# A change to a kernel

A Trainium2 kernel in raw Bass. Each change is traced through the code before it is run; then its result is given, and at the end why.

## The inputs

From the reference program:

~~~python
D_MODEL = 1024
BATCH = 1
SEQ = 512
DEPTH = 2
N_EVEN = (DEPTH + 1) // 2
N_ODD = DEPTH // 2
MIX_WIDTH = D_MODEL
EPS = 1e-6
HG_DIM = 128
HG_WIDTH = MIX_WIDTH // 2
HG_HEADS = HG_WIDTH // HG_DIM
DA_HEAD_DIM = 64
DA_V_DIM = 2 * DA_HEAD_DIM
DA_WIDTH = MIX_WIDTH - HG_WIDTH
DA_HEADS = DA_WIDTH // DA_V_DIM
DA_QK_WIDTH = DA_HEADS * 2 * DA_HEAD_DIM
Q_BLOCK = 128
GLA_HEADS = 4
GLA_DK = MIX_WIDTH // 2 // GLA_HEADS
GLA_DV = MIX_WIDTH // GLA_HEADS
GLA_GATE_RANK = 16
GLA_TAU = 16.0
CHUNK = 64
N_GROUPS = 4
EXPERTS_PER_GROUP = 4
N_EXPERTS = N_GROUPS * EXPERTS_PER_GROUP
TOP_K = 2
D_EXPERT = D_MODEL // 2
EVEN_SIZES = (HG_WIDTH, HG_WIDTH, HG_WIDTH, HG_WIDTH, DA_QK_WIDTH, DA_QK_WIDTH, DA_WIDTH)
EVEN_IN = 3584
ODD_SIZES = (GLA_HEADS * GLA_DK, GLA_HEADS * GLA_DK, GLA_HEADS * GLA_DV, MIX_WIDTH, GLA_GATE_RANK)
ODD_IN = 3088
kernel_name = 'hybrid_hgrn2_diffattn_gla_hmoe'
~~~

The reference program's inputs, by name, type and shape:

~~~text
x: float32 [1, 512, 1024]
attn_norm: float32 [2, 1024]
ffn_norm: float32 [2, 1024]
even_w_in: float32 [1, 1024, 3584]
even_w_out: float32 [1, 1024, 1024]
hg_lb_logits: float32 [1, 512]
hg_o_norm: float32 [1, 128]
da_q_norm: float32 [1, 64]
da_k_norm: float32 [1, 64]
da_lambda: float32 [1, 4, 64]
da_subln: float32 [1, 128]
odd_w_in: float32 [1, 1024, 3088]
gla_w_alpha: float32 [1, 16, 512]
gla_b_alpha: float32 [1, 512]
gla_o_norm: float32 [1, 256]
odd_w_out: float32 [1, 1024, 1024]
moe_w_group: float32 [2, 1024, 4]
moe_b_group: float32 [2, 4]
moe_w_router: float32 [2, 4, 1024, 4]
moe_b_router: float32 [2, 4, 4]
moe_w_gate: float32 [2, 16, 1024, 512]
moe_w_up: float32 [2, 16, 1024, 512]
moe_w_down: float32 [2, 16, 512, 1024]
~~~

## The kernel

This version passes the check below. Parts that the changes do not touch are left out, as marked.

~~~python
from contextlib import ExitStack
import concourse.bass as bass
from concourse import mybir
F32 = mybir.dt.float32
F32R = mybir.dt.float32r
I32 = mybir.dt.int32
U8 = mybir.dt.uint8
ALU = mybir.AluOpType
ACT = mybir.ActivationFunctionType
AX = mybir.AxisListType.X
P = 128
EPS = 1e-6
NEG = -1e30
class PsumBanks:
# ... lines 15 to 17 left out
        self.last = [None] * 8
        self.uses = {}
    def plan(self, key, banks):
        s = banks[0]
        before = sorted({self.last[b] for b in banks if self.last[b] is not None})
        self.count[s] += 1
        self.uses[key] = (s, self.count[s], before)
        for b in banks:
            self.last[b] = (s, self.count[s])
# ... lines 27 to 35 left out
    def acquire_in_loop(self, pe, key, i):
        s, n, _ = self.uses[key]
        pe.wait_ge(self.free[s], i + (n - 1))
    def wait_full(self, eng, key, i=0):
        s, n, _ = self.uses[key]
        eng.wait_ge(self.full[s], i + n)
    def filled(self, key):
        return self.full[self.uses[key][0]]
    def freed(self, key):
        return self.free[self.uses[key][0]]
class Chain:
    def __init__(self, eng, sem):
        self.eng, self.sem, self.n, self.i, self.per = eng, sem, 0, None, 0
# ... lines 49 to 61 left out
def build(nc, t):
    x_in = t["x"]
    B, T, D = x_in.shape
    NT = T // P
# ... lines 66 to 68 left out
    NH = 4
    DK = P
    DVS = (t["hg_o_norm"].shape[1], t["gla_o_norm"].shape[1])
    DA_D = t["da_q_norm"].shape[1]
    RANK = t["gla_w_alpha"].shape[1]
    NG, EPG = t["moe_w_group"].shape[2], t["moe_w_router"].shape[3]
    NE = NG * EPG
    NR = NG + NE
    DE = t["moe_w_gate"].shape[3]
    CAP = 96
    NX = (2 * T - 1) // CAP
    NB = NE + NX
    NBC = 32
    FULLS = T // CAP
    GC = 512
# ... lines 84 to 90 stand in the diff
    ODD = [("q", 0), ("k", 1), ("v", 2), ("v2", 3), ("g", 4), ("g2", 5)]
    MIX = [EVEN, ODD]
# ... lines 93 to 117 stand in the diff
                steps.append(("out", l, i))
            if 0 <= i - 1 < NT:
                steps.append(("oT", l, i - 1))
            if 0 <= i - 2 < NT:
                steps.append(("wo", l, 0, i - 2))
        for i in range(NT + 3):
            if i < NT:
                steps.append(("wo", l, 1, i))
# ... lines 126 to 132 left out
    def norm_steps(n):
        steps = []
# ... lines 135 to 143 left out
    NBK = [NH * dv // GC for dv in DVS]
    ctx = ExitStack()
    with ctx:
        base = nc.sbuf_base
        base += -base % 64
        cursor = [base]
        def at(name, shape, dt, offset):
            return nc.alloc_sbuf_tensor_at(name, shape, dt, offset=offset)
# ... lines 152 to 156 left out
        def sb(name, shape, dt=F32):
            o = cursor[0]
            cursor[0] += size_of(shape, dt)
            return at(name, shape, dt, o)
        def sem(name):
            return ctx.enter_context(nc.semaphore(name))
# ... lines 163 to 165 left out
        etmp = sb("exp_tmp", [P, 2, GC])
        ident = sb("ident", [P, P])
        masks = sb("level_masks", [P, LEVELS + 1, P], U8)
# ... lines 169 to 171 left out
        reset = sb("scan_reset", [P, T], U8)
# ... lines 173 to 177 left out
        lb = sb("lower_bound", [P, 4 * NH])
# ... lines 179 to 182 left out
        lamv = sb("lambda_vecs", [P, 4 * DA_D])
        lam = sb("lambda", [P, 4])
        balpha = sb("b_alpha", [P, NH])
        walpha = sb("w_alpha", [P, NH * DK])
# ... lines 187 to 192 stand in the diff
        el = sb("exp_last", [P, NH, NT])
        mx = sb("score_max", [P, 2, 2])
# ... lines 195 to 198 left out
        arena = cursor[0]
        h = sb("h", [P, NT, D])
# ... lines 201 to 209 stand in the diff
        S_at = cursor[0]
        S0 = sb("S0", [P, 2, NH, DVS[0]])
        stag = sb("da_stage", [P, 2, GC])
        assert cursor[0] <= nc.sbuf_usable_end
        dq_at = S_at - 2 * NH * T * 4
# ... lines 215 to 220 stand in the diff
        wgt = at("wgt", [P, 2, T], F32, w_at + 4 * T * 4)
        wgtT = at("wgtT", [P, 2, T], F32, w_at + 6 * T * 4)
        cursor[0] = arena + 2 * NT * D * 4
# ... lines 224 to 239 left out
        for name, shape in dict(
            L=[NT, NR], gmax=[NT], cand=[NT, NG], m=[NT], ohg=[NT, NG], eg=[NT, NG], gsum=[NT], sel=[NT, EPG, NG],
            xl=[NT, EPG], m1=[NT], oh1=[NT, EPG], xl2=[NT, EPG], m2=[NT], oh2=[NT, EPG], e2=[NT], den=[NT],
            wt=[2, NT], OH=[2, NT, NE], M=[NT, NE], R=[NT, NE], N=[NE], nx=[NE], off=[NE], q=[NT, NE], j=[NT, NE],
            b=[NT, NE], tA=[NT, NE], bc=[2, NT], jc=[2, NT], sl=[2, NT], ein=[16, NE], ein2=[16, NE], eidf=[16],
        ).items():
# ... lines 246 to 258 left out
        PS = ctx.enter_context(nc.psum_tensor("PS", [P, 8, GC], F32))
        hbuf = [nc.dram_tensor(f"h_rows{l}", (T, D), F32).ap() for l in range(NL)]
        ybuf = [nc.dram_tensor(f"y_rows{l}", (NB * CAP, D), F32).ap() for l in range(NL)]
        bk = PsumBanks([sem(f"bank{b}_full") for b in range(8)], [sem(f"bank{b}_free") for b in range(8)])
# ... lines 263 to 270 left out
        v_step, a_step = sem("vector_step"), sem("scalar_step")
        sq_done, mean_ready, root_ready = sem("sq_done"), sem("mean_square_ready"), sem("root_ready")
# ... lines 273 to 285 stand in the diff
        lam_s, lam_e = sem("lambda_sums"), sem("lambda_exps")
        h_stored = sem("h_stored")
# ... lines 288 to 298 left out
        ov_gathered = [sem(f"further_gathered{l}") for l in range(NL)]
        ov_pe = [sem(f"further_by_tensor{l}") for l in range(NL)]
# ... lines 301 to 320 stand in the diff
                    reader[first_group[l] + [k for k, _ in MIX[l]].index(s[2])] = s
                    if s[2] not in ("dq", "dk"):
                        qkv_no[s] = len(qkv_no) + 1
# ... lines 324 to 331 stand in the diff
                elif kind == "out":
                    if s[2] < NT - 1:
                        bk.plan(("dS", l, s[2]), [4, 5][:NBK[l]])
                    bk.plan(s, [6, 7][:NBK[l]])
                elif kind == "da":
                    i = s[2]
                    if i < NT * NH:
                        bk.plan(("score", i), [4, 5] if i % 2 == 0 else [2, 3])
# ... lines 340 to 357 left out
        def bank(key):
            return PS[:, bk.uses[key][0], :]
        def expert_loop(eng, body, link=None):
# ... lines 361 to 387 left out
            return SPLITS * ((3 * NE - 2) * l + pos - 2) + part + 1
        def parts(l, p0, par, part):
# ... lines 390 to 395 stand in the diff
            def place_free(n, b=0):
                if n - 3 in reader:
# ... lines 398 to 401 left out
            def cols(w, c):
# ... lines 403 to 407 left out
            for l in range(NL):
# ... lines 409 to 416 left out
                def load(name, e, dst, done):
                    src = t["moe_w_" + name][l, bass.ds(e, 1)].rearrange("a (k p) n -> p (a k) n", p=P)
                    if name == "down":
                        dst = dst.rearrange("p (k c) n -> p k (c n)", c=2)
                    sp.dma_start(dst, src).then_inc(done, 16)
# ... lines 422 to 478 left out
        def _(pool):
            pool.memset(ident[:], 0.0).then_inc(consts, 1)
# ... lines 481 to 510 left out
            roots = [0]
            def power(dst):
                roots[0] += 1
                pool.wait_ge(mean_ready, roots[0])
                pool.tensor_tensor(dst, dst, neghalf[:, 0:dst.shape[-1]], ALU.pow).then_inc(root_ready, 1)
            for l in range(NL):
                for s in STEPS[l]:
# ... lines 518 to 524 stand in the diff
                    for part in range(SPLITS):
                        pool.wait_ge(w_hi, high_count(l, pos, part))
                        w, hi, lo = parts(l, pos, 0, part)
                        pool.tensor_tensor(lo, w, hi.bitcast(F32), ALU.subtract).then_inc(w_lo_first, 1)
# ... lines 529 to 544 left out
                    gather_outputs(l, NE)
        @block.scalar
# ... lines 547 to 560 stand in the diff
                if n:
                    sc.wait_ge(h_ready, NT * n)
                w = t["attn_norm"] if n % 2 == 0 else t["ffn_norm"]
                param(normw[:], w[n // 2:n // 2 + 1, :].broadcast_to([P, D]), nw_loaded)
# ... lines 565 to 572 left out
            def row_stat(n, i):
                if etmp_uses[0]:
                    sc.wait_ge(etmp_free, etmp_uses[0])
                act_(etmp[:].rearrange("p a b -> p (a b)"), x[:, i], ACT.Square,
                     accum_out=xss[:, i:i + 1]).then_inc(sq_done, 1)
                sc.wait_ge(sq_done, NT * n + i + 1)
            def head_norm(key, dv):
# ... lines 580 to 583 left out
                act_(etmp[:, 0:nbk], z, ACT.Square).then_inc(e_ready, 1)
# ... lines 585 to 592 left out
            for l in range(NL):
                for s in STEPS[l]:
                    kind = s[0]
                    if kind == "x":
                        _, n, i = s
# ... lines 598 to 602 left out
                    elif kind in ("hT", "oT"):
# ... lines 604 to 609 left out
                        sc.sem_inc(bk.freed(key), 1)
                        if kind == "hT" and i == NT - 1:
                            if s[1] + 1 < 2 * NL:
                                load_norm(s[1] + 1)
                            if s[1] == 0:
                                sc.wait_ge(lam_s, 1)
                                act_(lam[:, 0:2], lam[:, 2:4], ACT.Exp).then_inc(lam_e, 1)
                                param(balpha[:], t["gla_b_alpha"][0].rearrange("(h p) -> p h", p=P), par2)
                                param(walpha[0:RANK, :], t["gla_w_alpha"][0], par2)
                                param(wa[:], t["odd_w_in"][0][:, NH * 2 * DK + 2 * D:].rearrange(
                                    "(k p) n -> p k n", p=P), par2)
                            if s[1] == 2:
# ... lines 622 to 633 stand in the diff
                        z = bank(s)
                        if what in ("dq", "dk"):
                            take_etmp()
                            act_(etmp[:, 0], z, ACT.Square).then_inc(e_ready, 1)
                        else:
                            if what == "f":
                                link(act_(C[:, u], z, ACT.Sigmoid))
                                link(act_(K[:, u], z, ACT.Sigmoid, scale=-1.0))
                            elif what == "q" and l == 0:
                                link(act_(Q[:, u], z, ACT.Silu))
                            elif what in ("g", "g2"):
                                c0 = GC if what == "g2" else 0
                                link(act_(G[:, u, c0:c0 + GC], z, ACT.Silu))
                            elif what == "v":
                                link(act_(h[:, u, 0:GC], z, ACT.Copy))
# ... lines 649 to 655 stand in the diff
                        what, u = s[2:]
                        bk.wait_full(sc, s)
                        dst, w = (dqT, dqw) if what == "dq" else (dkT, dkw)
                        link(act_(dst[:, :, u * P:(u + 1) * P], bank(s).rearrange("p (h n) -> p h n", h=NH),
# ... lines 660 to 687 stand in the diff
                        head_norm(s, DVS[l])
# ... lines 689 to 692 left out
                    elif kind == "da":
                        i = s[2]
                        j = i - 2
                        if 0 <= j < NT * NH:
# ... lines 697 to 701 left out
                            sc.sem_inc(bk.freed(key), 1)
                        if i < NT * NH:
# ... lines 704 to 708 left out
                            for c in range(2):
                                link(act_(prob[:, i % 2, c, 0:n], PS[:, s0 + c, 0:n], ACT.Exp, scale=DASCALE,
                                          bias=nb[:, i % 2, c:c + 1], accum_out=sm[:, i % 2, c:c + 1]))
                            sc.sem_inc(p_ready, 1)
                            sc.sem_inc(bk.freed(("score", i)), 1)
# ... lines 714 to 716 left out
                def high(p0, b=0, par=0):
                    wait_loaded(sc, l, p0, b, par)
                    for part in range(SPLITS):
                        w, hi, _ = parts(l, p0, par, part)
                        act_(hi, w, ACT.Copy).then_inc(w_hi, 1)
# ... lines 722 to 724 left out
                act_(rt["eg"][:], rt["eg"][:], ACT.Exp).then_inc(r_eg, 1)
                sc.wait_ge(r_x2, l + 1)
                act_(rt["e2"][:], rt["e2"][:], ACT.Exp).then_inc(r_e2, 1)
                def rows_T(b, par):
                    key = ("xgT", l)
                    bk.wait_full(sc, key, b)
                    act_(xgTh[:, par].rearrange("p (g k) n -> p g (k n)", g=2), PS[:, 4:6, 0:4 * CAP], ACT.Copy).then_inc(xgTh_ready, 1)
                def silu(b):
# ... lines 733 to 737 left out
                    sc.sem_inc(bk.freed(("gate", l)), 1)
                def block_act(b, par):
                    is_int = isinstance(b, int)
                    last = is_int and b == NE - 1
# ... lines 742 to 763 left out
                    sc.sem_inc(bk.freed(key), 1)
# ... lines 765 to 774 left out
                with sc.If(more > 0):
                    with sc.Fori(0, NX) as b:
# ... lines 777 to 782 left out
                        act_(ex[0:CAP], PS[0:CAP, 0, :], ACT.Silu).then_inc(ov_act[l], 1)
# ... lines 784 to 795 left out
        def _(pe):
            pe.wait_ge(consts, 11)
            n_st = 0
            for l in range(NL):
# ... lines 800 to 802 left out
                for s in STEPS[l]:
                    kind = s[0]
                    if kind in ("hT", "oT"):
# ... lines 806 to 812 left out
                        for g in range(2):
                            k = (*s, g)
                            bk.acquire(pe, k)
                            for c in range(4):
                                d = (4 * g + c) * P
                                ins = pe.transpose(bank(k)[:, c * P:(c + 1) * P], src[:, i, d:d + P], ident[:])
                            ins.then_inc(bk.filled(k), 1)
                    elif kind == "alpha":
# ... lines 821 to 824 left out
                        bk.acquire(pe, s)
# ... lines 826 to 831 stand in the diff
                            bk.acquire(pe, key)
                            pe.matmul(bank(key), walpha[0:RANK, u * P:(u + 1) * P], aT[0:RANK, :], start=True,
                                      stop=True).then_inc(bk.filled(key), 1)
                    elif kind in ("proj", "half"):
                        _, _, what, u = s
                        s = ("proj", *s[1:])
                        g = n_g + [k for k, _ in MIX[l]].index(what)
# ... lines 839 to 859 left out
                    elif kind == "dT":
                        n_st += 1
                        pe.wait_ge(st_ready, n_st)
                        bk.acquire(pe, s)
                        for c in range(NH):
                            ins = pe.transpose(bank(s)[:, c * P:(c + 1) * P],
# ... lines 866 to 898 stand in the diff
                            key = ("dS", l, i)
                            pe.wait_ge(keT_ready, (NT - 1) * l + i + 1)
# ... lines 901 to 907 stand in the diff
                        o_ = PS[:, 6:6 + NBK[l], :].rearrange("p a b -> p (a b)")
                        if i:
                            pe.wait_ge(S_ready, (NT - 1) * l + i)
                        for c in range(NH):
                            ins = pe.matmul(o_[:, c * dv:(c + 1) * dv], AT[:, i, c], h[:, i, c * dv:(c + 1) * dv],
# ... lines 913 to 917 left out
                    elif kind == "da":
                        i = s[2]
                        if i == 0:
                            pe.wait_ge(daT, 2 * NT)
                            pe.wait_ge(QKV_a, qkv_no[("proj", 0, "dv", 3)])
# ... lines 923 to 955 left out
                    elif kind == "wo":
                        _, _, c, i = s
# ... lines 958 to 994 left out
                for k in range(2 * NT):
# ... lines 996 to 998 left out
                    ins.then_inc(bk.filled(key) if k == 2 * NT - 1 else idx_step, 1)
# ... lines 1000 to 1037 left out
                def block_pe(b, par):
                    is_int = isinstance(b, int)
                    last = is_int and b == NE - 1
# ... lines 1041 to 1069 left out
                pe.wait_ge(bk.freed(("down", l)), bk.uses[("down", l)][1] + NE - 1)
# ... lines 1071 to 1097 left out
        @block.vector
        def _(ve):
# ... lines 1100 to 1106 stand in the diff
            def rsqrt(dst, sums, n):
                roots[0] += 1
                ts(dst, sums, 1.0 / n, EPS, ALU.mult, ALU.add).then_inc(mean_ready, 1)
                ve.wait_ge(root_ready, roots[0])
            def head_norm(key, dv, outer, dst):
                z = PS[:, bk.uses[key][0]:bk.uses[key][0] + NH * dv // GC, :].rearrange("p a b -> p (a b)")
# ... lines 1113 to 1115 left out
                ve.sem_inc(etmp_free, 1)
# ... lines 1117 to 1122 left out
                ve.sem_inc(bk.freed(key), 1)
            def constants():
                link(ve.memset(AT[:], 0.0))
                link(ve.memset(reset[:], 1.0))
                link(ve.memset(reset[:].rearrange("p (i j) -> p i j", j=P)[:, :, 0], 0.0))
                ve.wait_ge(par1, 16 * 8)
                link(tt(lb[:, NH:2 * NH], lb[:, 0:NH], lb[:, 0:NH], ALU.subtract))
                link(ts(lb[:, NH:2 * NH], lb[:, NH:2 * NH], 1.0, None, ALU.add))
                link(ve.reciprocal(lbt[:, 0], lb[:, NH:2 * NH]))
# ... lines 1132 to 1138 stand in the diff
                    ins = red(lam[:, 2 + c:3 + c], v[:, 2 * c], AX, ALU.add)
                    if c == 0:
# ... lines 1141 to 1143 left out
                link(ts(subw[:], subw[:], 1.0 - LAM0, None, ALU.mult))
                ve.wait_ge(consts, 11)
                link(tt(xx[:], ii[:], jj[:], ALU.bitwise_xor))
                link(tt(m1_[:], ii[:], jj[:], ALU.is_gt))
                for s in range(LEVELS):
# ... lines 1149 to 1156 stand in the diff
                    if kind == "h":
                        _, n, i = s
# ... lines 1159 to 1162 left out
                        ve.wait_ge(sq_done, NT * n + i + 1)
                        rsqrt(xrs[:, i:i + 1], xss[:, i:i + 1], D)
                        stt(h[:, i], x[:, i], xrs[:, i:i + 1], normw[:], ALU.mult, ALU.mult).then_inc(h_ready, 1)
# ... lines 1166 to 1174 left out
                    elif kind in ("hT", "oT"):
# ... lines 1176 to 1180 left out
                        ve.sem_inc(bk.freed(key), 1)
                        if s == ("hT", 0, NT - 1):
                            constants()
                    elif kind == "alpha":
                        link(ve.memset(AT[:], 0.0))
                        ve.wait_ge(par2, 16 * 4)
                        bk.wait_full(ve, s)
# ... lines 1188 to 1206 stand in the diff
                        if what in ("g", "g2"):
                            ve.wait_ge(QKV_a, qkv_no[s])
                            c0 = GC if what == "g2" else 0
                            dv = DVS[l]
                            gd = G[:, u, c0:c0 + GC].rearrange("p (h n) -> p h n", n=dv)
                            link(tt(gd, gd, onw[:, 0:dv].unsqueeze(1).broadcast_to([P, GC // dv, dv]), ALU.mult))
# ... lines 1213 to 1276 stand in the diff
                        if i < NT - 1:
                            key = ("dS", l, i)
# ... lines 1279 to 1281 left out
                            ds_ = PS[:, 4:4 + NBK[l], :].rearrange("p a b -> p (a b)")
# ... lines 1283 to 1291 left out
                            ve.sem_inc(bk.freed(key), 1)
                        head_norm(s, dv, lambda c: G[:, i, c * dv:(c + 1) * dv], G[:, i, 0:NH * dv])
                    elif kind == "da":
# ... lines 1295 to 1299 left out
                        if i < NT * NH:
# ... lines 1301 to 1307 left out
                            ts(nb[:, i % 2], mx[:, i % 2], -DASCALE, None, ALU.mult).then_inc(nb_ready, 1)
                        i -= 1
                        if 0 <= i < NT * NH:
# ... lines 1311 to 1313 left out
                            else:
                                bk.wait_full(ve, ("inter", 0, NT - 2))
# ... lines 1316 to 1319 left out
                            stt(wgt[:, i % 2, 0:n], prob[:, i % 2, 1, 0:n], rs[:, i % 2, 1:2], wgt[:, i % 2, 0:n],
                                ALU.mult, ALU.add).then_inc(wgt_ready, 1)
# ... lines 1322 to 1325 left out
                    elif kind == "wo":
                        _, _, c, i = s
# ... lines 1328 to 1330 left out
                        ve.sem_inc(bk.freed(s), 1)
# ... lines 1332 to 1338 left out
                ve.sem_inc(bk.freed(key), 1)
# ... lines 1340 to 1382 left out
                ve.sem_inc(bk.freed(key), 1)
# ... lines 1384 to 1404 left out
                for c in range(2):
                    for i in range(NT):
                        k = c * NT + i
                        if k >= 2:
                            ve.wait_ge(idx_step, (2 * NT - 1) * l + k - 1)
# ... lines 1410 to 1417 left out
                ve.sem_inc(bk.freed(key), 1)
# ... lines 1419 to 1429 left out
                def low(p0, b=0, par=0):
                    for part in range(SPLITS):
                        w, hi, lo = parts(l, p0, par, part)
                        ve.wait_ge(w_hi, b * (3 * SPLITS) + high_count(l, p0, part))
                        tt(lo, w, hi.bitcast(F32), ALU.subtract).then_inc(w_lo, 1)
                def rows_T(b, par):
# ... lines 1436 to 1442 left out
                    ve.sem_inc(bk.freed(key), 1)
                def times_up(b):
                    ve.wait_ge(ex_ready, b + (l * NE + 1))
                    if l or not isinstance(b, int) or b:
                        s_, n_, _ = bk.uses[("actT", l)]
# ... lines 1448 to 1451 left out
                    ve.sem_inc(bk.freed(("up", l)), 1)
                def block_ve(b, par):
                    is_int = isinstance(b, int)
                    last = is_int and b == NE - 1
# ... lines 1456 to 1464 left out
                    ve.sem_inc(bk.freed(key), 1)
# ... lines 1466 to 1483 left out
            for i in range(NT):
                for c in range(2):
# ... lines 1486 to 1489 left out
                    stt(x[:, i], yg[:, k % 4], rt["wt"][:, c, i:i + 1], x[:, i], ALU.mult, ALU.add).then_inc(x_new, 1)
# ... lines 1491 to 1508 left out
~~~

## The check

Each version is built for the chip and then run in the instruction-level simulator with its race detector on. The run must end, and the outputs must be finite and agree with the reference within bounds. A version can fail by a data race, a semaphore race, a deadlock, NaN or inf, wrong values, a read of memory that it has not written, or a refusal by the build. The simulator fills memory that was never written with NaN and refuses most reads of bytes that still belong to an earlier tile.

## Change 1, to the kernel above

~~~diff
--- before.py
+++ after.py
@@ -84,7 +84,7 @@
     LAM0 = 0.2
     QSCALE = float(DK) ** -0.5
     DASCALE = float(DA_D) ** -0.5
-    GATE_SCALE = (1.0, 1.0 / 16.0)
+    GATE_SCALE = 1.0 / 16.0
     LEVELS = 7
     assert (B, NT, KD, NL, HW, DE, NH * DVS[1]) == (1, 4, 8, 2, 512, 512, D) and NB <= NBC
     EVEN = [("f", 1), ("q", 0), ("dq", 4), ("dk", 5), ("dv", 6), ("v", 2), ("g", 3)]
@@ -93,25 +93,27 @@
     first_group = [0, len(EVEN) + 2]
     def mixer_steps(l):
         units = [("proj", l, k, u) for k, _ in MIX[l] for u in range(4)]
-        levels = [[("cum", l), ("prep", l, 0)]]
-        for s in range(1, LEVELS):
-            levels.append([("prep", l, s), ("mm", l, s - 1), ("put", l, s - 1)])
-        levels.append([("mm", l, LEVELS - 1), ("put", l, LEVELS - 1)])
-        levels.append([("mm", l, LEVELS), ("put", l, LEVELS), ("inter", l)])
+        levels = []
+        for e in range(LEVELS + 1):
+            for p in range(2):
+                levels.append(([("put", l, e - 1, p), ("upd", l, e, p)] if e else []) + [("mm", l, e, p)])
+        last = [("put", l, LEVELS, p) for p in range(2)] + [("upd", l, LEVELS + 1, p) for p in range(2)]
         da = [("da", l, i) for i in range(NT * NH + 3)] if l == 0 else []
-        steps = ([("alpha", l)] if l == 1 else []) + units[:4 * 2]
-        late = None
+        steps = units[:8] if l == 0 else units[:4] + [("alpha", l)] + units[4:6] + [("alpha2", l)] + units[6:8]
+        steps.append(("cum", l))
+        late = []
         for n, unit in enumerate(units[8:]):
-            if l == 0 and n >= 12:
-                steps += [("half", *unit[1:]), da[2 * (n - 12)]]
-            steps.append(unit)
-            if late:
-                steps.append(late)
-            late = ("dT", *unit[1:]) if unit[2] in ("dq", "dk") else None
-            if n < len(levels):
-                steps += levels[n]
-            if l == 0 and n >= 12:
-                steps.append(da[2 * (n - 12) + 1])
+            if n < 8:
+                steps += levels[2 * n] + [("half", *unit[1:])] + late + levels[2 * n + 1] + [unit]
+            elif l == 0 and n >= 12:
+                steps += [("half", *unit[1:]), da[2 * (n - 12)], unit, da[2 * (n - 12) + 1]]
+            else:
+                steps += [unit] + late
+            if n == 8:
+                steps += last
+            if n == 9:
+                steps.append(("inter", l))
+            late = [("stage", *unit[1:]), ("dT", *unit[1:])] if unit[2] in ("dq", "dk") else []
         steps += da[16:]
         for i in range(NT + 2):
             if i < NT:
@@ -187,6 +189,8 @@
         wa = sb("w_a", [P, KD, RANK])
         ss = sb("sum_sq", [P, 8])
         rstd = sb("rstd", [P, 8])
+        dsum = sb("da_sum_sq", [P, 2, 8])
+        dstd = sb("da_rstd", [P, 2, 8])
         xss = sb("x_sum_sq", [P, NT])
         xrs = sb("x_rstd", [P, NT])
         neghalf = sb("minus_half", [P, 8])
@@ -201,9 +205,11 @@
         hT = sb("hT", [P, KD, T])
         Q = sb("Q", [P, NH, T])
         K = sb("K", [P, NH, T])
+        c_at = cursor[0]
         C = sb("C", [P, NH, T])
         G = sb("G", [P, NT, D])
-        W = sb("W", [P, 2, NH * T])
+        w_first = cursor[0]
+        cursor[0] += 2 * NH * T * 4
         AT = sb("AT", [P, NT, NH, P])
         dqT = sb("dqT", [P, NH, T])
         dkT = sb("dkT", [P, NH, T])
@@ -215,6 +221,10 @@
         S1 = at("S1", [P, 2, NH, DVS[1]], F32, dq_at)
         aT = at("aT", [P, T], F32, dq_at + 2 * NH * DVS[1] * 4)
         S = [S0, S1]
+        decays = [C[:]] + [at(f"decay{n}", [P, NH, T >> n], F32, w_first + 4 * NH * (T - (T >> (n - 1))))
+                           for n in range(1, LEVELS)] + [el[:]]
+        keT = at("keT", [P, NT - 1, NH * P], F32, c_at)
+        zab = at("log_sigmoid_in", [P, 2, NH * T], F32, w_first)
         QE = Q[:].rearrange("p h n -> p (h n)")
         w_at = dq_at - NT * NH * P * 4 - 2 * NH * T * 4
         prob = at("prob", [P, 2, 2, T], F32, w_at)
@@ -273,13 +283,11 @@
         h_ready, hT_a, hT_v = sem("h_ready"), sem("hT_by_scalar"), sem("hT_by_vector")
         x_new = sem("x_updated")
         e_ready, etmp_free = sem("exp_ready"), sem("exp_tmp_free")
-        sig_ready = sem("sigmoid_ready")
-        C_ready = sem("log_decay_ready")
         QKV_a, QKV_v = sem("heads_by_scalar"), sem("heads_by_vector")
         st_ready, daT = sem("da_staged"), sem("daT_ready")
         aT_ready = sem("aT_ready")
-        D_ready, E_ready, X_ready = sem("diff_ready"), sem("decay_ready"), sem("scaled_ready")
-        mm_done, put_done = sem("level_scored"), sem("level_put")
+        X_ready, put_done = sem("scaled_ready"), sem("level_put")
+        f_ready, z_ready, ln_ready = sem("decays_ready"), sem("gate_in_ready"), sem("softplus_ready")
         keT_ready, S_ready = sem("keT_ready"), sem("state_ready")
         o_done = sem("o_done")
         nb_ready, p_ready, wgt_ready, wT_ready = sem("bias_ready"), sem("prob_ready"), sem("wgt_ready"), sem("wgtT_ready")
@@ -301,20 +309,22 @@
         ov_act = [sem(f"further_by_scalar{l}") for l in range(NL)]
         ov_ve = [sem(f"further_by_vector{l}") for l in range(NL)]
         ov_y = [sem(f"further_outputs{l}") for l in range(NL)]
-        lb_ready = sem("lower_bound_ready")
         ov_stored = [sem(f"further_stored{l}") for l in range(NL)]
-        idx_step, v_half = sem("idx_step"), sem("vector_half")
+        idx_step = sem("idx_step")
         gather_issued, group_taken = sem("gather_issued"), sem("group_taken")
+        def stage_root(what, u):
+            return NT + (NT if what == "dk" else 0) + u + 1
         reader, qkv_no, tr_no = {}, {}, {}
         for l in range(NL):
             for s in STEPS[l]:
                 kind = s[0]
                 if kind == "alpha":
                     bk.plan(s, [4])
+                elif kind == "alpha2":
                     for u in range(4):
-                        bk.plan((*s, u), [u])
+                        bk.plan((*s, u), [4 + u])
                 elif kind == "half":
-                    bk.plan(("proj", *s[1:]), [s[3] % 2])
+                    bk.plan(("proj", *s[1:]), [s[3] % 2 if s[2] in ("v", "g") and l == 0 else s[3]])
                 elif kind == "proj":
                     if s not in bk.uses:
                         bk.plan(s, [s[3]])
@@ -324,8 +334,8 @@
                 elif kind == "dT":
                     bk.plan(s, [s[3]])
                 elif kind == "mm":
-                    for i in range(NT):
-                        bk.plan((*s, i), [4 + i])
+                    for c in (2 * s[3], 2 * s[3] + 1):
+                        bk.plan((*s, c), [4 + c])
                 elif kind == "inter":
                     for i in range(NT - 1):
                         bk.plan((*s, i), [4 + i])
@@ -390,6 +400,8 @@
             j = place(l, p0, par)
             r = slice(part * KS, (part + 1) * KS)
             return ew[j][:, r], whi[:, (p0 + par) % 2, r], ew_lo[j][:, r]
+        def scaled_count(l, e, p):
+            return (2 * LEVELS + 3) * l + (2 * e + p if e else 1)
         block = ctx.enter_context(nc.Block())
         @block.sync
         def _(sp):
@@ -518,7 +530,7 @@
                     if s[0] == "h":
                         power(xrs[:, s[2]:s[2] + 1])
                     elif s[0] == "proj" and s[2] in ("dq", "dk"):
-                        power(rstd[:])
+                        power(dstd[:, s[3] % 2])
                     elif s[0] == "out" or s[0] == "da" and s[2] >= 3 and (s[2] - 3) % NH == NH - 1:
                         power(rstd[:, 0:NH])
                 for pos in range(2):
@@ -547,14 +559,11 @@
         def _(sc):
             link = Chain(sc, a_step)
             act_ = sc.activation
-            etmp_uses, e_uses, sig_uses = [0], [0], [0]
+            etmp_uses = [0]
             def take_etmp():
                 if etmp_uses[0]:
                     sc.wait_ge(etmp_free, etmp_uses[0])
                 etmp_uses[0] += 1
-            def wait_sums():
-                sig_uses[0] += 1
-                sc.wait_ge(sig_ready, sig_uses[0])
             def param(dst, src, s):
                 sc.dma_start(dst, src, allow_slow_non_contiguous=True).then_inc(s, 16)
             def load_norm(n):
@@ -622,12 +631,13 @@
                                 param(onw[:], t["gla_o_norm"].broadcast_to([P, DVS[1]]), par2)
                             if s[1] % 2 == 0:
                                 load_router(l)
-                    elif kind == "alpha":
-                        for u in range(4):
-                            wait_sums()
-                            link(act_(etmp[:, 1], etmp[:, 1], ACT.Exp, scale=-1.0))
-                            act_(etmp[:, 1], etmp[:, 1], ACT.Ln, bias=1.0).then_inc(e_ready, 1)
-                            etmp_uses[0] += 1
+                    elif kind == "alpha2":
+                        sc.wait_ge(z_ready, NH)
+                        link(act_(zab[:, 1], zab[:, 1], ACT.Exp, scale=-1.0))
+                        act_(zab[:, 1], zab[:, 1], ACT.Ln, bias=1.0).then_inc(ln_ready, 1)
+                    elif kind == "cum" and l == 1:
+                        sc.wait_ge(ln_ready, 2)
+                        act_(C[:], C[:], ACT.Exp, scale=GATE_SCALE).then_inc(f_ready, 1)
                     elif kind == "proj":
                         _, _, what, u = s
                         bk.wait_full(sc, s)
@@ -649,7 +659,8 @@
                             elif what in ("v2", "dv"):
                                 link(act_(h[:, u, GC:D], z, ACT.Copy))
                             else:
-                                link(act_((Q if what == "q" else K)[:, u], z, ACT.Copy))
+                                dst, scale = (Q, 1.0) if what == "q" else (K, QSCALE)
+                                link(act_(dst[:, u], z, ACT.Copy, scale=scale))
                             sc.sem_inc(QKV_a, 1)
                             sc.sem_inc(bk.freed(s), 1)
                     elif kind == "dT":
@@ -660,28 +671,11 @@
                              ACT.Copy, scale=w[:, 0:1]))
                         sc.sem_inc(daT, 1)
                         sc.sem_inc(bk.freed(s), 1)
-                    elif kind == "cum":
-                        if l == 0:
-                            sc.wait_ge(lb_ready, 1)
-                            for u in range(NH):
-                                link(act_(C[:, u], C[:, u], ACT.Ln, scale=lb[:, 2 * NH + u:2 * NH + u + 1],
-                                          bias=lb[:, NH + u:NH + u + 1]))
-                                sc.sem_inc(C_ready, 1)
-                    elif kind == "prep":
-                        sc.wait_ge(D_ready, (LEVELS + 1) * l + s[2] + 1)
-                        buf = W[:, s[2] % 2]
-                        act_(buf, buf, ACT.Exp, scale=GATE_SCALE[l]).then_inc(E_ready, 1)
                     elif kind == "inter":
-                        sc.wait_ge(D_ready, (LEVELS + 1) * (l + 1))
-                        act_(W[:, 1], W[:, 1], ACT.Exp, scale=GATE_SCALE[l]).then_inc(E_ready, 1)
-                        c_last = C[:].rearrange("p h (i j) -> p h i j", j=P)[:, :, :, P - 1]
-                        link(act_(el[:], c_last, ACT.Exp, scale=GATE_SCALE[l]))
-                        act_(W[:, 0], C[:].rearrange("p h n -> p (h n)"), ACT.Exp,
-                             scale=GATE_SCALE[l]).then_inc(E_ready, 1)
                         for i in range(NT - 1):
                             key = (*s, i)
                             bk.wait_full(sc, key)
-                            link(act_(K[:, i], bank(key), ACT.Copy))
+                            link(act_(keT[:, i], bank(key), ACT.Copy))
                             sc.sem_inc(keT_ready, 1)
                             sc.sem_inc(bk.freed(key), 1)
                     elif kind == "out":
@@ -826,6 +820,7 @@
                         for k in range(KD):
                             ins = pe.matmul(bank(s)[0:RANK, :], wa[:, k, :], hT[:, k, :], start=k == 0, stop=k == KD - 1)
                         ins.then_inc(bk.filled(s), 1)
+                    elif kind == "alpha2":
                         pe.wait_ge(aT_ready, 1)
                         for u in range(4):
                             key = (*s, u)
@@ -866,33 +861,29 @@
                                                stag[:, s[3] % 2, c * P:(c + 1) * P], ident[:])
                         ins.then_inc(bk.filled(s), 1)
                     elif kind == "mm":
-                        lev = s[2]
-                        if lev < LEVELS:
-                            pe.wait_ge(X_ready, (LEVELS + 2) * l + lev + 1)
-                        for i in range(NT):
-                            key = (*s, i)
+                        _, _, e, p = s
+                        pe.wait_ge(X_ready, scaled_count(l, e, p))
+                        for c in (2 * p, 2 * p + 1):
+                            key = (*s, c)
                             bk.acquire(pe, key)
-                            for c in range(NH):
-                                if lev < LEVELS:
-                                    a = b = W[:, lev % 2, c * T + i * P:c * T + (i + 1) * P]
-                                else:
-                                    a, b = K[:, c, i * P:(i + 1) * P], Q[:, c, i * P:(i + 1) * P]
-                                ins = pe.matmul(bank(key)[:, c * P:(c + 1) * P], a, b, start=True, stop=True)
+                            for i in range(NT):
+                                cols = slice(i * P, (i + 1) * P)
+                                ins = pe.matmul(bank(key)[:, cols], K[:, c, cols], Q[:, c, cols], start=True, stop=True)
                             ins.then_inc(bk.filled(key), 1)
                     elif kind == "inter":
-                        pe.wait_ge(X_ready, (LEVELS + 2) * l + LEVELS + 1)
+                        pe.wait_ge(X_ready, scaled_count(l, LEVELS + 1, 1))
                         for i in range(NT - 1):
                             key = (*s, i)
                             bk.acquire(pe, key)
                             for c in range(NH):
                                 ins = pe.transpose(bank(key)[:, c * P:(c + 1) * P],
-                                                   W[:, 1, c * T + i * P:c * T + (i + 1) * P], ident[:])
+                                                   K[:, c, i * P:(i + 1) * P], ident[:])
                             ins.then_inc(bk.filled(key), 1)
                     elif kind == "out":
                         i = s[2]
                         dv = DVS[l]
                         if i == 0:
-                            pe.wait_ge(X_ready, (LEVELS + 2) * l + LEVELS + 2)
+                            pe.wait_ge(X_ready, scaled_count(l, LEVELS + 1, 1))
                             pe.wait_ge(QKV_a, max(v for k, v in qkv_no.items() if k[1] == l and k[2] in ("v", "v2")))
                             pe.wait_ge(put_done, 4 * (LEVELS + 1) * (l + 1))
                         if i < NT - 1:
@@ -901,7 +892,7 @@
                             bk.acquire(pe, key)
                             ds_ = PS[:, 4:4 + NBK[l], :].rearrange("p a b -> p (a b)")
                             for c in range(NH):
-                                ins = pe.matmul(ds_[:, c * dv:(c + 1) * dv], K[:, i, c * P:(c + 1) * P],
+                                ins = pe.matmul(ds_[:, c * dv:(c + 1) * dv], keT[:, i, c * P:(c + 1) * P],
                                                 h[:, i, c * dv:(c + 1) * dv], start=True, stop=True)
                             ins.then_inc(bk.filled(key), 1)
                         bk.acquire(pe, s)
@@ -1100,7 +1091,7 @@
             link = Chain(ve, v_step)
             tt, ts, stt, cp = ve.tensor_tensor, ve.tensor_scalar, ve.scalar_tensor_tensor, ve.tensor_copy
             red = ve.tensor_reduce
-            e_uses, halves, n_st, roots = [0], [0], [0], [0]
+            e_uses, n_st, roots = [0], [0], [0]
             def wait_e():
                 e_uses[0] += 1
                 ve.wait_ge(e_ready, e_uses[0])
@@ -1132,7 +1123,7 @@
                 link(tt(lbt[:, 1], lb[:, NH:2 * NH], lbt[:, 0], ALU.mult))
                 link(tt(lb[:, NH:2 * NH], lbt[:, 1], lbt[:, 1], ALU.subtract))
                 link(ts(lb[:, 2 * NH:3 * NH], lb[:, NH:2 * NH], -1.0, 1.0, ALU.mult, ALU.add))
-                ve.sem_inc(lb_ready, 1)
+                link(ts(lb[:, 3 * NH:4 * NH], lb[:, 2 * NH:3 * NH], QSCALE, None, ALU.mult))
                 for c in range(2):
                     v = lamv[:].rearrange("p (a n) -> p a n", a=4)
                     link(tt(v[:, 2 * c], v[:, 2 * c], v[:, 2 * c + 1], ALU.mult))
@@ -1149,8 +1140,6 @@
                     link(stt(m2_[:], xx[:], float(1 << s), m1_[:], ALU.is_ge, ALU.mult))
                     link(stt(masks[:, s], xx[:], float(2 << s), m2_[:], ALU.is_lt, ALU.mult))
                 link(tt(masks[:, LEVELS], ii[:], jj[:], ALU.is_equal))
-            Cf = C[:].rearrange("p h n -> p (h n)")
-            Qf, Kf = Q[:].rearrange("p h n -> p (h n)"), K[:].rearrange("p h n -> p (h n)")
             for l in range(NL):
                 for s in STEPS[l]:
                     kind = s[0]
@@ -1188,19 +1177,17 @@
                         link(cp(aT[0:RANK, :], bank(s)[0:RANK, :]))
                         ve.sem_inc(aT_ready, 1)
                         ve.sem_inc(bk.freed(s), 1)
+                    elif kind == "alpha2":
                         for u in range(4):
                             key = (*s, u)
                             bk.wait_full(ve, key)
-                            b_ = balpha[:, u:u + 1]
-                            if u == 0:
-                                ve.wait_ge(sq_done, NT * (2 * l + 1))
-                            link(ts(etmp[:, 0], bank(key), b_, None, ALU.add))
-                            link(stt(etmp[:, 1], etmp[:, 0], -1.0, etmp[:, 0], ALU.mult, ALU.max))
+                            zu, zm = (zab[:, c, u * T:(u + 1) * T] for c in range(2))
+                            link(ts(zu, bank(key), balpha[:, u:u + 1], None, ALU.add))
                             ve.sem_inc(bk.freed(key), 1)
-                            ve.sem_inc(sig_ready, 1)
-                            wait_e()
-                            link(stt(C[:, u], etmp[:, 0], 0.0, etmp[:, 1], ALU.min, ALU.subtract))
-                            ve.sem_inc(etmp_free, 1)
+                            stt(zm, zu, -1.0, zu, ALU.mult, ALU.max).then_inc(z_ready, 1)
+                        ve.wait_ge(ln_ready, 1)
+                        stt(C[:].rearrange("p h n -> p (h n)"), zab[:, 0], 0.0, zab[:, 1], ALU.min, ALU.subtract
+                            ).then_inc(ln_ready, 1)
                     elif kind == "proj":
                         _, _, what, u = s
                         z = bank(s)
@@ -1213,64 +1200,60 @@
                         elif what in ("dq", "dk"):
                             wait_e()
                             e0 = etmp[:, 0]
-                            link(red(ss[:], e0.rearrange("p (g n) -> p g n", n=DA_D), AX, ALU.add))
+                            link(red(dsum[:, u % 2], e0.rearrange("p (g n) -> p g n", n=DA_D), AX, ALU.add))
                             ve.sem_inc(etmp_free, 1)
-                            rsqrt(rstd[:], ss[:], DA_D)
-                            n_st[0] += 1
-                            if n_st[0] > 2:
-                                prev = ("dT", 0, "dq" if n_st[0] - 3 < NT else "dk", (n_st[0] - 3) % NT)
-                                bk.wait_full(ve, prev)
-                            link(tt(stag[:, u % 2].rearrange("p (g n) -> p g n", n=DA_D),
-                                    z.rearrange("p (g n) -> p g n", n=DA_D),
-                                    rstd[:].unsqueeze(2).broadcast_to([P, 8, DA_D]), ALU.mult))
-                            ve.sem_inc(st_ready, 1)
-                            ve.sem_inc(bk.freed(s), 1)
+                            roots[0] += 1
+                            ts(dstd[:, u % 2], dsum[:, u % 2], 1.0 / DA_D, EPS, ALU.mult, ALU.add).then_inc(mean_ready, 1)
+                    elif kind == "stage":
+                        _, _, what, u = s
+                        key = ("proj", *s[1:])
+                        n_st[0] += 1
+                        ve.wait_ge(root_ready, stage_root(what, u))
+                        if n_st[0] > 2:
+                            prev = ("dT", 0, "dq" if n_st[0] - 3 < NT else "dk", (n_st[0] - 3) % NT)
+                            bk.wait_full(ve, prev)
+                        link(tt(stag[:, u % 2].rearrange("p (g n) -> p g n", n=DA_D),
+                                bank(key).rearrange("p (g n) -> p g n", n=DA_D),
+                                dstd[:, u % 2].unsqueeze(2).broadcast_to([P, 8, DA_D]), ALU.mult))
+                        ve.sem_inc(st_ready, 1)
+                        ve.sem_inc(bk.freed(key), 1)
                     elif kind == "cum":
                         ve.wait_ge(QKV_a, qkv_no[("proj", l, MIX[l][1][0], NH - 1)])
                         ve.wait_ge(QKV_a, qkv_no[("proj", l, MIX[l][0][0], NH - 1)])
-                        link(ts(Qf, Qf, QSCALE, None, ALU.mult))
                         if l == 0:
-                            link(tt(K[:], K[:], lb[:, 2 * NH:3 * NH].unsqueeze(2).broadcast_to([P, NH, T]), ALU.mult))
-                            ve.wait_ge(C_ready, NH)
-                        for c in range(NH):
-                            ins = ve.tensor_tensor_scan(C[:, c], reset[:], C[:, c], 0.0, ALU.mult, ALU.add)
-                        link(ins)
-                    elif kind == "prep":
-                        lev = s[2]
-                        half = 1 << lev
-                        buf = W[:, lev % 2].rearrange("p (m c j) -> p m c j", c=2, j=half)
-                        Cv = Cf.rearrange("p (m c j) -> p m c j", c=2, j=half)
-                        mid = Cv[:, :, 0, half - 1:half].broadcast_to([P, NH * T // (2 * half), half])
-                        if lev >= 2:
-                            for i in range(NT):
-                                bk.wait_full(ve, ("mm", l, lev - 2, i))
-                        tt(buf[:, :, 0], mid, Cv[:, :, 0], ALU.subtract).then_inc(v_half, 1)
-                        halves[0] += 1
-                        tt(buf[:, :, 1], Cv[:, :, 1], mid, ALU.subtract).then_inc(D_ready, 1)
-                        ve.wait_ge(v_half, halves[0])
-                        ve.wait_ge(E_ready, (LEVELS + 2) * l + lev + 1)
-                        Kv = Kf.rearrange("p (m c j) -> p m c j", c=2, j=half)
-                        Qv = Qf.rearrange("p (m c j) -> p m c j", c=2, j=half)
-                        tt(buf[:, :, 0], buf[:, :, 0], Kv[:, :, 0], ALU.mult)
-                        link(tt(buf[:, :, 1], buf[:, :, 1], Qv[:, :, 1], ALU.mult))
+                            for c in range(NH):
+                                ts(K[:, c], K[:, c], lb[:, 3 * NH + c:3 * NH + c + 1], None, ALU.mult)
+                            for c in range(NH):
+                                ins = ts(C[:, c], C[:, c], lb[:, 2 * NH + c:2 * NH + c + 1], lb[:, NH + c:NH + c + 1],
+                                         ALU.mult, ALU.add)
+                            link(ins)
                         ve.sem_inc(X_ready, 1)
+                        if l == 1:
+                            ve.wait_ge(f_ready, 1)
+                    elif kind == "upd":
+                        _, _, e, p = s
+                        for c in (2 * p, 2 * p + 1):
+                            bk.wait_full(ve, ("mm", l, e - 1, p, c))
+                        hs = slice(2 * p, 2 * p + 2)
+                        if e == 1:
+                            tt(Q[:, hs], Q[:, hs], C[:, hs], ALU.mult).then_inc(X_ready, 1)
+                        else:
+                            half = 1 << (e - 2)
+                            Qv, Kv = (a[:, hs].rearrange("p h (m c j) -> p (h m) c j", c=2, j=half) for a in (Q, K))
+                            G_s = decays[e - 2][:, hs].rearrange("p h (m c) -> p (h m) c", c=2)
+                            shape = [P, NH * T // (4 * half), half]
+                            tt(Qv[:, :, 1], Qv[:, :, 1], G_s[:, :, 0:1].broadcast_to(shape), ALU.mult)
+                            tt(Kv[:, :, 0], Kv[:, :, 0], G_s[:, :, 1:2].broadcast_to(shape), ALU.mult).then_inc(X_ready, 1)
+                            link(tt(decays[e - 1][:, hs].rearrange("p h m -> p (h m)"), G_s[:, :, 0], G_s[:, :, 1], ALU.mult))
                     elif kind == "put":
-                        for i in range(NT):
-                            key = ("mm", *s[1:], i)
+                        _, _, e, p = s
+                        for c in (2 * p, 2 * p + 1):
+                            key = ("mm", *s[1:], c)
                             bk.wait_full(ve, key)
-                            m = masks[:, s[2]].unsqueeze(1).broadcast_to([P, NH, P])
-                            link(ve.copy_predicated(AT[:, i], m, bank(key).rearrange("p (h n) -> p h n", h=NH)))
+                            m = masks[:, e - 1 if e else LEVELS].unsqueeze(1).broadcast_to([P, NT, P])
+                            link(ve.copy_predicated(AT[:, :, c], m, bank(key).rearrange("p (i n) -> p i n", i=NT)))
                             ve.sem_inc(bk.freed(key), 1)
                             ve.sem_inc(put_done, 1)
-                    elif kind == "inter":
-                        n = (LEVELS + 2) * l + LEVELS
-                        Cv = C[:].rearrange("p h (i j) -> p (h i) j", j=P)
-                        last = Cv[:, :, P - 1:P].broadcast_to([P, NH * NT, P])
-                        tt(W[:, 1].rearrange("p (m j) -> p m j", j=P), last, Cv, ALU.subtract).then_inc(D_ready, 1)
-                        ve.wait_ge(E_ready, n + 1)
-                        tt(W[:, 1], W[:, 1], Kf, ALU.mult).then_inc(X_ready, 1)
-                        ve.wait_ge(E_ready, n + 2)
-                        tt(QE, W[:, 0], Qf, ALU.mult).then_inc(X_ready, 1)
                     elif kind == "out":
                         i = s[2]
                         dv = DVS[l]
~~~

### Trace

1. Hunks in order.
 - `GATE_SCALE` becomes a scalar.
 - `mixer_steps` is rebuilt around `mm/put/upd` steps per (e, p), plus `alpha2`, `stage` and wider use of `half`.
 - `dsum`, `dstd` are added (128 B). `W` becomes a bare 16384-byte gap at `w_first`. `decays`, `keT` and `zab` are placed over old bytes.
 - Semaphores for diff, decay, sigmoid, log decay, lower bound and halves go; `f_ready`, `z_ready`, `ln_ready` come. Bank plans for `alpha2`, `half`, `mm` change; `scaled_count` is new.
 - Pool: the root goes to `dstd`. Scalar: log-sigmoid is batched, K takes QSCALE, `inter` only copies to `keT`. Tensor: `mm` per head, transposes from K. Vector: `lb[3NH:]`, `alpha2`, `stage`, `cum`, `upd`, `put`.

2. Is the overlay sound? `decays[n]` starts at `w_first + 16*(512-(512>>(n-1)))`: offsets 0, 4096, 6144, 7168, 7680, 7936, with sizes 4096, 2048, 1024, 512, 256, 128. They abut and end at 8064. `zab` takes 2·2048·4 = 16384, the whole gap. `keT` takes 3·512·4 = 6144 inside the 8192 bytes of C. The cursor skip equals the old W, so `dq_at` and `w_at` keep their relation. Growth is 128 B, too small to sum.

3. Step list. `levels` has 16 entries; trips n = 0..7 consume `levels[2n]` and `levels[2n+1]`. n = 0: mm(0,0), half, mm(0,1), unit. n = 7: put(6,0), upd(7,0), mm(7,0), half, stage/dT of unit 6, the p = 1 trio, unit. n = 8 drains `late` and then runs `last`: put(7,p), upd(8,p). n = 9 is `inter`. In layer 0, n = 0..7 are dq and dk; `late` is empty by n = 12, so the `da` branch drops no stage.

4. `X_ready` counts: `cum` gives 1 and `upd` gives 8·2 = 16, so 17 per layer = `2*LEVELS + 3`. mm(0,p) waits for 1, mm(1,0) for 2, mm(7,1) for 15, `inter` for 17; layer 1 adds 17. `put_done`: 8·2·2 = 32 per layer, against `4*(LEVELS+1)` = 32. Both agree.

5. Is the block recursion the right mathematics? At e = 0 K and Q are plain and the mask is `masks[LEVELS]`, the diagonal. At e = 1 `Q*C` gives q·f_t and mask 0 takes pairs in neighbouring blocks of 1: the decay from s to t is f_t. At e = 2, half = 1: the right Q takes the left block's product, the left K the right block's, and `decays[1]` is their product, 256 per head. At e = 8, half = 64: Q carries decay from the start of its 128-row chunk, K to the end, and `decays[7]` = `el` holds 512>>7 = 4 products. These are exactly what `inter` and `out` need. Per p at half = 1, the Q view is [P,512,2,1], `shape` is 2048/4 = 512 by 1, and `G_s` is [P,512,2]; at half = 64 it is 8 blocks on both sides. All factors are at most 1, so no overflow appears.

6. Scales. Layer 0: K is multiplied by `lb[3NH+c]` = (1−lb)·QSCALE, and C becomes (1−lb)·sigmoid + lb, formerly the argument of Ln. Layer 1: K is copied with `scale=QSCALE`, and C is exp(logsigmoid/16). Moving QSCALE from Q to K changes no product, the state's included. With `lb_ready` gone, both `lb` writer and reader are Vector, with `link` after the write.

7. Do unlinked Vector instructions race? In `upd` e = 1, `tt(Q...)` has no link, and upd(2,p) reads the same Q. Between them stands `bk.wait_full(ve, ("mm", l, e - 1, p, c))`; that matmul waited for `X_ready` at that very count, so the write had landed. The same chain covers K, and the wait for both heads covers the overwrite of matmul operands. The unlinked `tt(Qv...)` precedes `tt(Kv...).then_inc(X_ready, 1)`: the Trainium skill states that VectorE's queue is strict FIFO and that the next operation normally starts after the pipe drains. It warns, however, that the drain alone does not make data visible to a dependent read. Here Q's reader is Tensor, gated by the later K instruction, a full pass behind. `decays[e-1]` is linked before its next read.

8. `keT` over C: C's last readers are upd(2,p), whose products are linked. Tensor's `inter` waits for 17, and Scalar writes `keT` after `bk.wait_full(sc, key)`. K's old role as destination ends, so K is only read by the transposes. An early expert load into C's bytes would matter, but Sync's waits are left out.

9. `prob` lies over `decays`. Scalar's Exp needs the bias that Vector sends with `nb_ready`, after its last linked `upd`; the wait itself is in left-out lines 704 to 708, but `nb[:, i % 2]` is its operand in the unchanged code.

10. Roots. Four `h` roots come first, so dq u is 5+u and dk u is 9+u, as `stage_root` says. Pool walks the same list. Could `dstd[u%2]` be rewritten too soon? Stage u comes at n+1 before unit n+1, waits for its root and links its read; the slot is reused one unit later. `stag` keeps the wait on the dT two units back.

11. Removed waits. In `alpha` the `sq_done` wait guarded `etmp`, which is no longer touched there. `e_ready`, `etmp_free`, `etmp_uses` and `wait_e` each lose four together. `ln_ready`: Scalar raises it to 1 after `z_ready` 4; Vector waits for 1, writes C and raises it to 2; Scalar's `cum` waits for 2. The two increments are ordered, so no wait can be met by the wrong one. `f_ready` then releases Vector before C is read.

12. Banks and cycles. `alpha` uses 4, `alpha2` 4..7, `mm` 4+c, half and proj of n < 8 use u, dT uses u. At n = 4 half(dk,0) wants bank 0, freed by Scalar at dT(dq,0) in n = 1. dT(u) wants the bank that `stage` frees before it. Vector's `stage` needs only Pool and earlier Tensor work; Tensor's dT follows it. No cycle appears. The half/proj matmul body (839 to 859) is left out; it already serves half/proj pairs, and the printed plan code `if s not in bk.uses` handles any.

13. `put` writes `AT[:, :, c]` as [P,4,128] from bank 4+c with columns by i; `out` reads `AT[:, i, c]`, consistent. The layer 1 memset stays in `alpha`, before the first put. Operands all start at partition 0.

14. Weighing: no printed line yields a fault. The riskiest new access is Scalar's write of `keT` over C, closed by `scaled_count(l, LEVELS + 1, 1)` and the bank wait. Remaining risk sits in left-out lines: the `half` body, Sync's early loads, and stray uses of removed names. The forecast is a pass.

Verdict before the run: it passes the check (chance of passing: 82 in 100).

### Result

The version passed the check. It also gave the right result on a Trainium2 chip.

## Why change 1 passed

A near version read memory that it had not written, or went out of bounds:

~~~text
RuntimeError: Attempt to read data for sbuf tensor keT_105 (id: 62) accessed memory that's potentially conflicting with
  - wgt_108 (line 153, 
~~~

From that version to this one:

~~~diff
--- before.py
+++ after.py
@@ -206,4 +206,5 @@
         Q = sb("Q", [P, NH, T])
         K = sb("K", [P, NH, T])
+        c_at = cursor[0]
         C = sb("C", [P, NH, T])
         G = sb("G", [P, NT, D])
@@ -223,5 +224,5 @@
         decays = [C[:]] + [at(f"decay{n}", [P, NH, T >> n], F32, w_first + 4 * NH * (T - (T >> (n - 1))))
                            for n in range(1, LEVELS)] + [el[:]]
-        keT = at("keT", [P, NT - 1, NH * P], F32, w_first + 4 * NH * T)
+        keT = at("keT", [P, NT - 1, NH * P], F32, c_at)
         zab = at("log_sigmoid_in", [P, 2, NH * T], F32, w_first)
         QE = Q[:].rearrange("p h n -> p (h n)")
~~~

The place that could break most easily is `keT`. Scalar writes it at `inter`, in trip n = 9, but Tensor reads it at `out`. In layer 0 all the `da` steps lie between.

From the printed layout `dq_at` is the start of `dqT`, so `w_at` equals `w_first`. `prob` takes offsets 0 to 8192 of the gap, `wgt` 8192 to 12288 and `wgtT` 12288 to 16384.

The near version put `keT` at `w_first + 4 * NH * T`, offsets 8192 to 14336: chunks 0 and 1 under `wgt`, chunk 2 under `wgtT`. The `da` steps overwrote it, and the simulator refused a read of `keT_105` that conflicts with `wgt_108`. The reader is likely the `dS` matmul; the message is cut off and names no instruction.

Here `c_at` places its 6144 bytes in C's 8192. No printed `da` line touches C, whose last readers, in `upd` with e = 2, finish before `X_ready` reaches 17 in layer 0. `decays` ends at 8064, under `prob`, but is dead by then, and `el` has its own tile.

The rule comes from the message and the check: most reads of a tile's bytes since taken by another tile are refused.

The trace in hindsight. Steps 2 and 8 decided it: `keT` fits inside C, and C's readers are done before the write. They did not ask whether `keT` survives `da` until `out`; step 9 looked only at `prob` over `decays`, so the near version's overlap with `wgt` was never tested.

Step 6 is false in "changes no product, the state's included". `dS` multiplies `keT` by `h`, so the state now carries QSCALE, 128^-0.5; the output agrees because Q no longer does.

The other counts recheck, 17, 32 and 8064 among them. Steps 8, 9 and 12 rested partly on left-out lines (Sync's loads, the `nb_ready` wait, the `half` body). The pass settles those doubts for this run; the chip's right result is separate support.

To carry over. When a tile is moved onto reused bytes, check not only that the old owner's readers are done before its first write, but every aliased tile written between that write and its last read. Turn chained offsets such as `w_at` and `w_first` into one set of byte ranges.
